# A change to a kernel

A Trainium2 kernel in Tile. Each change is traced through the code before it is run; then its result is given, and at the end why.

## The inputs

From the reference program:

~~~python
D_MODEL = 1024
BATCH = 1
SEQ = 256
DEPTH = 2
N_MIXERS = 3
GDN_DK = 128
GDN_DV = 128
GDN_HEADS = D_MODEL // GDN_DK
GDN_CONV = 4
GDN_CHUNK = 64
GDN_QK = GDN_HEADS * GDN_DK
GDN_V = GDN_HEADS * GDN_DV
GDN_IN = 2 * GDN_QK + 2 * GDN_V + 2 * GDN_HEADS
MOBA_DH = 128
MOBA_HEADS = D_MODEL // MOBA_DH
MOBA_BLOCK = 256
MOBA_TOPK = 3
MOBA_QBLOCK = 16
ROPE_THETA = 500000.0
ROPE_DIMS = MOBA_DH // 4
RET_DK = 256
RET_DV = 512
RET_HEADS = D_MODEL // RET_DK
RET_CHUNK = 128
XPOS_BASE = 10000.0
D_FF = ((8 * D_MODEL + 3 * 256 - 1) // (3 * 256)) * 256
DEEPNORM_ALPHA = (2 * DEPTH) ** 0.25
DEEPNORM_BETA = (8 * DEPTH) ** -0.25
LN_EPS = 1e-5
NORM_EPS = 1e-6
NEG_INF = -1e30
F32 = jnp.float32
kernel_name = 'hybrid_gdn_moba_retention_deepnorm'
_drawn_inputs = setup_inputs
def setup_inputs(seed: int = 0) -> dict:
    key = jax.random.key(seed)
    ks = jax.random.split(key, 24)
    n_a = len(range(0, DEPTH, N_MIXERS))
    n_b = len(range(1, DEPTH, N_MIXERS))
    n_c = len(range(2, DEPTH, N_MIXERS))
    def dense(k, shape, fan_in, gain=1.0):
        return jax.random.normal(k, shape, F32) * (gain * fan_in ** -0.5)
    def gain(k, shape):
        return 1.0 + 0.02 * jax.random.normal(k, shape, F32)
    x = jax.random.normal(ks[0], (BATCH, SEQ, D_MODEL), F32)
    a_w_in = dense(ks[1], (n_a, D_MODEL, GDN_IN), D_MODEL)
    a_conv = dense(ks[2], (n_a, GDN_CONV, 2 * GDN_QK + GDN_V), GDN_CONV)
    a_a_log = jnp.log(jax.random.uniform(ks[3], (n_a, GDN_HEADS), F32, 1.0, 16.0))
    dt = jnp.exp(jax.random.uniform(ks[4], (n_a, GDN_HEADS), F32, math.log(1e-3), math.log(1e-1)))
    a_dt_bias = dt + jnp.log(-jnp.expm1(-dt))
    a_norm_g = gain(ks[5], (n_a, GDN_DV))
    a_w_out = dense(ks[6], (n_a, GDN_V, D_MODEL), GDN_V, DEEPNORM_BETA)
    b_w_qkv = dense(ks[7], (n_b, D_MODEL, 3 * MOBA_HEADS * MOBA_DH), D_MODEL)
    b_w_out = dense(ks[8], (n_b, MOBA_HEADS * MOBA_DH, D_MODEL), MOBA_HEADS * MOBA_DH, DEEPNORM_BETA)
    c_w_in = dense(ks[9], (n_c, D_MODEL, 2 * RET_HEADS * RET_DK + 2 * RET_HEADS * RET_DV), D_MODEL)
    c_gn_g = gain(ks[10], (n_c, RET_HEADS * RET_DV))
    c_w_out = dense(ks[11], (n_c, RET_HEADS * RET_DV, D_MODEL), RET_HEADS * RET_DV, DEEPNORM_BETA)
    f_w13 = dense(ks[12], (DEPTH, D_MODEL, 2 * D_FF), D_MODEL)
    f_w2 = dense(ks[13], (DEPTH, D_FF, D_MODEL), D_FF, DEEPNORM_BETA)
    ln1_g = gain(ks[14], (DEPTH, D_MODEL))
    ln1_b = 0.02 * jax.random.normal(ks[15], (DEPTH, D_MODEL), F32)
    ln2_g = gain(ks[16], (DEPTH, D_MODEL))
    ln2_b = 0.02 * jax.random.normal(ks[17], (DEPTH, D_MODEL), F32)
    return {'x': x, 'a_w_in': a_w_in, 'a_conv': a_conv, 'a_a_log': a_a_log, 'a_dt_bias': a_dt_bias,
            'a_norm_g': a_norm_g, 'a_w_out': a_w_out, 'b_w_qkv': b_w_qkv, 'b_w_out': b_w_out,
            'c_w_in': c_w_in, 'c_gn_g': c_gn_g, 'c_w_out': c_w_out, 'f_w13': f_w13, 'f_w2': f_w2,
            'ln1_g': ln1_g, 'ln1_b': ln1_b, 'ln2_g': ln2_g, 'ln2_b': ln2_b}
def setup_inputs(seed=0):
    import zlib
    import numpy as np
    out = dict(_drawn_inputs(seed))
    spreads = {}
    factors = {'a_norm_g': 21.988}
    for name, (base, spread) in spreads.items():
        noise = np.random.default_rng([zlib.crc32(name.encode()), seed]).standard_normal(out[name].shape)
        drawn = base * np.exp(spread * noise) if base else spread * noise
        out[name] = jnp.asarray(drawn.astype(out[name].dtype))
    for name, factor in factors.items():
        out[name] = (out[name] * factor).astype(out[name].dtype)
    return out
~~~

## The kernel

This version passes the check below. Parts that the changes do not touch are left out, as marked.

~~~python
import math
from contextlib import ExitStack
import numpy as np
import concourse.bass as bass
import concourse.tile as tile
from concourse import mybir
from concourse._compat import with_exitstack
F32 = mybir.dt.float32
F32R = mybir.dt.float32r
AF = mybir.ActivationFunctionType
OP = mybir.AluOpType
AX = mybir.AxisListType
P = 128
D = 1024
SEQ = 256
NT = SEQ // P
KT = D // P
H = 8
HC = 2 * H
DFF = 2816
NFF = DFF // P
ALPHA = 4.0 ** 0.25
SCALE = 128.0 ** -0.5
NEG = -1e30
WCOLS = 2048
NB8 = 9
DEBUG = True
NT2 = 6
NRAW = 3
# ... lines 30 to 37 stand in the diff
    nc = tc.nc
    cst = ctx.enter_context(tc.tile_pool(name="cst", bufs=1))
    wp = ctx.enter_context(tc.tile_pool(name="wp", bufs=1))
    big = ctx.enter_context(tc.tile_pool(name="big", bufs=1))
    wk = ctx.enter_context(tc.tile_pool(name="wk", bufs=2))
    psum = ctx.enter_context(tc.tile_pool(name="psum", bufs=1, space=bass.MemoryType.PSUM))
    dram = ctx.enter_context(tc.tile_pool(name="dram", bufs=1, space=bass.MemoryType.DRAM))
    ctx.enter_context(tc.manual_schedule())
    def b8(name, shape, dtype=F32):
        return big.tile(shape, dtype, tag="b8", name=name, bufs=NB8)
    def t2(name, shape=(P, 512)):
        return wk.tile(list(shape), F32, tag="t2", name=name, bufs=NT2)
    def bank(tag, name):
        return psum.tile([P, 512], F32, tag=tag, name=name, bufs=4)
    def quad(tag, name):
        return bank(tag, name).rearrange("p (a b) -> p a b", a=4)
    def act(out_, in_, func=AF.Copy, **kw):
        nc.scalar.activation(out_, in_, func, **kw)
    def tt(out_, a, b, op):
        nc.vector.tensor_tensor(out_, a, b, op=op)
    def stt(out_, a, s, b, op0, op1, **kw):
        nc.vector.scalar_tensor_tensor(out_, a, s, b, op0=op0, op1=op1, **kw)
    def split(hi, lo, src):
        act(hi, src)
        tt(lo, src, hi.bitcast(F32), OP.subtract)
    class Stream:
# ... lines 64 to 69 stand in the diff
            self.raw[i] = wp.tile([P, WCOLS], F32, tag="raw", name=f"raw{i}", bufs=NRAW)
            nc.sync.dma_start(self.raw[i], wst[i])
        def first(self, s):
            if s == 0:
                self.loaded = 1
# ... lines 75 to 103 stand in the diff
                del self.hi[self.freed], self.lo[self.freed]
                self.freed += 1
    ws = Stream()
    threads = []
    def spawn(gen, wait=0):
        threads.append([gen, wait])
    ticks = [0]
    def DBG(*a):
        if DEBUG:
# ... lines 113 to 119 stand in the diff
                try:
                    t[1] += next(t[0])
                except StopIteration:
                    threads.remove(t)
                    break
    done = set()
    def until(*names):
        n = 0
        while not done.issuperset(names):
            tick()
            n += 1
        if n:
            DBG(f"until {names}: {n} idle ticks")
    def drain():
        while threads:
            tick()
    def proj_w(ps, chunk, f, nf):
        w = nf * P
        hi, lo = (c.rearrange("p (k c) -> p k c", c=w) for c in chunk)
        c = slice(f * P, (f + 1) * P)
        n = 0
        for k in range(KT):
# ... lines 142 to 148 stand in the diff
        n = 0
        for j, ch in enumerate(chunks):
            hi, lo = (c.rearrange("p (k c) -> p k c", c=512) for c in ch)
            for k in range(4):
# ... lines 153 to 160 stand in the diff
        oh, ol = ot
        for n in range(2):
            c = slice(n * 512, (n + 1) * 512)
# ... lines 164 to 170 stand in the diff
            lnt[row] = load_gb(row), b8(f"h{row}", [P, 2, D]), b8(f"y{row}", [P, 2, D])
        gb, hnew, yy = lnt[row]
# ... lines 173 to 217 stand in the diff
                            bass.AP(tensor=lnp.tensor, offset=lnp.offset + 2 * row * D, ap=[[0, P], [1, 2 * D]]))
        return gb
    def new_acc(name):
        return [[bank("A", f"{name}{t}{n}") for n in range(2)] for t in range(2)]
    xraw = b8("xraw", [P, KT, SEQ])
    for s in range(4):
        nc.sync.dma_start(xraw[:, 2 * s:2 * s + 2], xT[:, 2 * s:2 * s + 2])
        ws.first(s)
    wg = cst.tile([P, KT, 16], F32, name="wg")
    nc.sync.dma_start(wg, wgate)
    ws.load()
    al = cst.tile([P, 2, H], F32, name="al")
    nc.sync.dma_start(al[:, 0], bass.AP(tensor=alog.tensor, offset=alog.offset, ap=[[0, P], [1, H]]))
    nc.sync.dma_start(al[:, 1], bass.AP(tensor=dtb.tensor, offset=dtb.offset, ap=[[0, P], [1, H]]))
    cw = cst.tile([P, 24, 4], F32, name="cw")
    nc.sync.dma_start(cw, conv)
    ws.load()
    ng = cst.tile([P, 1], F32, name="ng")
    nc.sync.dma_start(ng, normg)
    rp = cst.tile([32, 2, SEQ], F32, name="rp")
    nc.sync.dma_start(rp, rope)
    gbT = cst.tile([P, 4, 2, KT], F32, name="gbT")
    nc.sync.dma_start(gbT, lnpT)
    ones = cst.tile([P, P], F32, name="ones")
    nc.gpsimd.memset(ones, 1.0)
    ident = cst.tile([P, P], F32, name="ident")
    nc.gpsimd.affine_select(ident, ones, pattern=[[-1, P]], compare_op=OP.is_equal, fill=0.0, base=0,
                            channel_multiplier=1)
    upper = cst.tile([P, P], F32, name="upper")
    nc.gpsimd.affine_select(upper, ones, pattern=[[1, P]], compare_op=OP.is_ge, fill=0.0, base=0,
                            channel_multiplier=-1)
    cmask = cst.tile([P, 2 * P], F32, name="cmask")
    nc.gpsimd.memset(cmask, 0.0)
    nc.gpsimd.affine_select(cmask[:, P:], cmask[:, P:], pattern=[[-1, P]], compare_op=OP.is_ge, fill=NEG,
                            base=0, channel_multiplier=1)
    m16T = cst.tile([P, P], F32, name="m16T")
    nc.gpsimd.memset(m16T, 0.0)
    for b in range(4):
        nc.gpsimd.memset(m16T[32 * b:32 * b + 16, 32 * b + 16:32 * b + 32], 1.0)
# ... lines 257 to 269 stand in the diff
    e2f = e2.rearrange("p h c -> p (h c)")
    bB = cst.tile([P, 16], F32, name="bB")
    big_t = {}
    X = b8("X", [P, HC, P])
    V = b8("V", [P, HC, P])
    xB = cst.tile([P, 16, 16], F32, name="xB")
    def gates():
        pg = bank("A", "pgate")
        for k in range(KT):
# ... lines 279 to 285 stand in the diff
        nc.tensor.transpose(pg2[:, 128:256], m16T, ident)
        nc.vector.tensor_copy(mask16, pg2[:, 128:256])
        ba = cst.tile([P, 2, H, 2], F32, name="ba")
        nc.vector.tensor_copy(ba, pg2[:, :32].rearrange("p (c s h) -> p s h c", c=2, s=2))
        gt = cst.tile([P, 5, H, 2], F32, name="gt")
        act(gt[:, 0], ba[:, 0], AF.Exp, scale=-1.0)
        xa = gt[:, 1]
        tt(xa, ba[:, 1], al[:, 1, :, None].to_broadcast([P, H, 2]), OP.add)
        act(gt[:, 2], xa, AF.Abs)
        act(gt[:, 2], gt[:, 2], AF.Exp, scale=-1.0)
        ea = cst.tile([P, H], F32, name="ea")
        act(ea, al[:, 0], AF.Exp)
        nc.vector.tensor_scalar(gt[:, 0], gt[:, 0], 1.0, None, op0=OP.add)
        nc.vector.reciprocal(beta, gt[:, 0])
        nc.vector.tensor_scalar(gt[:, 3], gt[:, 2], 2.0, None, op0=OP.add)
        nc.vector.reciprocal(gt[:, 3], gt[:, 3])
        tt(gt[:, 2], gt[:, 2], gt[:, 3], OP.mult)
        tt(gt[:, 3], gt[:, 2], gt[:, 2], OP.mult)
        nc.vector.tensor_scalar(gt[:, 4], gt[:, 3], 1.0 / 15, 1.0 / 13, op0=OP.mult, op1=OP.add)
        for m in (11, 9, 7, 5, 3, 1):
            tt(gt[:, 4], gt[:, 4], gt[:, 3], OP.mult)
            nc.vector.tensor_scalar(gt[:, 4], gt[:, 4], 1.0 / m, None, op0=OP.add)
        stt(gt[:, 4], gt[:, 4], 2.0, gt[:, 2], OP.mult, OP.mult)
# ... lines 309 to 315 stand in the diff
        nc.tensor.matmul(pc[:, 16:32], ones, ggf, start=True, stop=True)
        nc.vector.tensor_copy(gc, pc[:, 0:16].rearrange("p (h c) -> p h c", c=2))
# ... lines 318 to 324 stand in the diff
        nc.vector.tensor_copy(stT, pst[:32, :P])
        d1 = dram.tile([32, P], F32, name="d1")
        nc.gpsimd.dma_start(d1, stT)
        grow = big_t["grow"] = b8("grow", [P, HC, P])
        nc.gpsimd.dma_start(grow.rearrange("p a b -> p (a b)"),
                            bass.AP(tensor=d1.tensor, offset=d1.offset + 16 * P, ap=[[0, P], [1, HC * P]]))
        for b in range(8):
            nc.gpsimd.dma_start(bB[16 * b:16 * b + 16], bass.AP(tensor=d1.tensor, offset=d1.offset + 16 * b,
                                                               ap=[[P, 16], [1, 16]]))
        dT = big_t["dT"] = b8("dT", [P, HC, P])
        gcb = gc.rearrange("p h c -> p (h c)")[:, :, None]
# ... lines 336 to 342 stand in the diff
        for t in (X, V, xB):
            nc.gpsimd.memset(t, 0.0)
    def conv_silu(dst, ps, ft0, name):
# ... lines 346 to 356 stand in the diff
            nc.tensor.transpose(ps[:, i], src[:, i // 2, (i % 2) * P:(i % 2 + 1) * P], ident)
        return ps
    def sumsq(ps, ss, j, name):
        for i in range(4):
            sq = wk.tile([P, P], F32, tag="sq", name=f"sq{name}{i}")
            act(sq, ps[:, i], AF.Square, accum_out=ss[:, 4 * j + i:4 * j + i + 1])
    kT = b8("kT", [P, H, SEQ])
    ssk = cst.tile([P, HC], F32, name="ssk")
    ssq = cst.tile([P, HC], F32, name="ssq")
    nk = cst.tile([P, HC], F32, name="nk")
    eq = cst.tile([P, HC], F32, name="eq")
# ... lines 368 to 392 stand in the diff
            spawn(inverse(), 5)
    def inverse():
        DBG("inverse")
        gdT = big_t["gdT"]
        nc.vector.tensor_scalar(nk, ssk, 1e-6, None, op0=OP.add)
        nc.gpsimd.tensor_tensor(nk, nk, phalf, op=OP.pow)
        done.add("nk")
# ... lines 400 to 406 stand in the diff
        nc.vector.tensor_scalar(cB[:, 0], diag, 1e-6, None, op0=OP.add)
        nc.vector.reciprocal(cB[:, 0], cB[:, 0])
        tt(cB[:, 0], cB[:, 0], bB, OP.mult)
        nc.vector.tensor_scalar(cB[:, 1], cB[:, 0], -1.0, None, op0=OP.mult)
        tt(gB, gB, cB[:, 1, None, :].to_broadcast([P, 16, 16]), OP.mult)
        nc.vector.tensor_copy(xB.rearrange("p a b -> p (a b)")[:, 0:256:17], cB[:, 0])
        tB = cst.tile([P, 256], F32, name="tB")
        for i in range(1, 16):
# ... lines 415 to 421 stand in the diff
        dX = dram.tile([8, HC, 16, 16], F32, name="dX")
        dXT = dram.tile([8, HC, 16, 16], F32, name="dXT")
# ... lines 424 to 472 stand in the diff
            nc.tensor.matmul(ps[:, i], lhs[:, i], rhs[:, i], start=True, stop=True)
        return ps
    def queries(j, ps):
        if j == 0:
# ... lines 477 to 492 stand in the diff
            nc.vector.tensor_scalar(eq, ssq, 1e-6, 128.0 * 1e-6, op0=OP.add, op1=OP.mult)
    def values(j, ps):
# ... lines 495 to 505 stand in the diff
    ms = cst.tile([P, 3, 2, H], F32, name="ms")
    eqv = eq.rearrange("p (h c) -> p c h", c=2)
    oT = {}
    def core(G):
        hs = slice(4 * G, 4 * G + 4)
        Vv, Av, nvv = (t.rearrange("p (h c) t -> p c h t", c=2) for t in (V, big_t["aT"], big_t["nv"]))
        k1, q1 = kT[:, hs, P:], big_t["qT"][:, hs, P:]
        if "oc" not in big_t:
            big_t["oc"] = b8("oc", [P, 2, D])
        oc = big_t["oc"]
        def sb(name, ps):
            t = t2(f"{name}{G}", (P, 4, P))
            act(t, ps)
# ... lines 519 to 550 stand in the diff
            oT["oTh"] = b8("oTh", [P, KT, SEQ], F32R)
# ... lines 552 to 572 stand in the diff
    ci = 0
    for which in (keys, queries, values):
        for j in range(4):
            ch = ws.get(ci)
            ps = bank("P", f"pc{ci}").rearrange("p (a b) -> p a b", a=2)
            for f in range(2):
                proj_w(ps[:, f], ch, f, 2)
                if ci == 0 and f == 0:
                    spawn(gates())
            ws.free()
            ci += 1
            spawn(which(j, ps))
    for G in range(2):
        ch = [ws.get(ci + i) for i in range(2)]
        for t in range(2):
            pz = bank("P", f"pz{G}{t}")
            proj_x(pz, ch, t)
            spawn(gate_out(G, t, pz))
        ws.free(2)
        ci += 2
    xres = b8("xres", [P, 2, D])
    nc.sync.dma_start(xres, xtok)
# ... lines 595 to 608 stand in the diff
        hts = {}
        def ht(f):
            if f // 4 not in hts:
                hts[f // 4] = b8(f"ht{li}_{f}", [P, 2, 4, SEQ], F32R)
            t = hts[f // 4]
            return t[:, 0, f % 4], t[:, 1, f % 4]
# ... lines 615 to 636 stand in the diff
        for t in range(2):
            until(("x", 2 * li, t))
            pg = bank("P", f"pg{li}{t}")
            proj_x(pg, [ws.get(ci), ws.get(ci + 1)], t)
            if t == 1:
                ws.free(2)
            pu = bank("P", f"pu{li}{t}")
            proj_x(pu, [ws.get(ci + 2), ws.get(ci + 3)], t)
            spawn(first(t, pg, pu))
        ws.free(2)
        ci += 4
        acc = new_acc(f"acc{li}")
        def ff(f):
            nonlocal ci
            ch = ws.get(ci)
            ps = bank("P", f"pf{li}{f}").rearrange("p (a b) -> p a b", a=2)
            for j in range(2):
                proj_w(ps[:, j], ch, j, 2)
            ws.free()
            ci += 1
            spawn(act_mul(f, ps))
        for p in range(7):
            ff(4 + 2 * p)
            ff(5 + 2 * p)
            ch = ws.get(ci)
            for k in range(2):
                for t in range(2):
                    until((f"ht{li}", t, 2 * p + k))
                    acc_out(acc, ht(2 * p + k), ch, k, t, p == 0 and k == 0, False)
            ws.free()
            ci += 1
        for f in range(18, 22):
            ff(f)
        for t in range(2):
            for f in range(14, 22):
                until((f"ht{li}", t, f))
                acc_out(acc, ht(f), ws.get(ci + (f - 14) // 2), f % 2, t, False, f == 21)
                if t == 1 and f % 2 == 1:
# ... lines 675 to 681 stand in the diff
        for G in range(2):
            until(("x", 1, t))
            pv = bank("P", f"pv{t}{G}")
            proj_x(pv, [ws.get(ci + 2 * G), ws.get(ci + 2 * G + 1)], t)
            act(vv[:, t, 512 * G:512 * G + 512], pv)
            if t == 1:
                ws.free(2)
    ci += 4
    aTh = b8("aTh", [P, KT, SEQ], F32R)
    aTl = b8("aTl", [P, KT, SEQ], F32R)
    def attention(h, ps):
        w = b8(f"at{h}", [P, 4, 512])
        qk, sw = (w[:, i].rearrange("p (a b) -> p a b", a=2) for i in range(2))
# ... lines 695 to 731 stand in the diff
        ch = ws.get(ci)
        ps = bank("P", f"pqk{h}").rearrange("p (a b) -> p a b", a=2)
        for j in range(2):
            proj_w(ps[:, j], ch, j, 2)
# ... lines 736 to 742 stand in the diff
    k = w.shape[0] // P
    return w[:, c0:c0 + cols].reshape(k, P, cols).transpose(1, 0, 2).reshape(P, k * cols)
def _weights(i):
    w = i["a_w_in"][0]
    ch = []
    for base in (1024, 0, 2048):
        ch += [_kchunk(w, base + 256 * j, 256) for j in range(4)]
    for g in range(2):
        ch += [_kchunk(w[512 * s:512 * s + 512], 3072 + 512 * g, 512) for s in range(2)]
    ch += [_kchunk(i["a_w_out"][0][256 * j:256 * j + 256], 0, D) for j in range(4)]
# ... lines 753 to 767 left out
    ch += ffn(0)
    w = i["b_w_qkv"][0]
    for g in range(2):
        ch += [_kchunk(w[512 * s:512 * s + 512], 2048 + 512 * g, 512) for s in range(2)]
    for h in range(H):
        ch.append(_kchunk(np.concatenate([w[:, h * P:(h + 1) * P], w[:, D + h * P:D + (h + 1) * P]], 1), 0, 256))
    ch += [_kchunk(i["b_w_out"][0][256 * j:256 * j + 256], 0, D) for j in range(4)]
    ch += ffn(1)
    return np.ascontiguousarray(np.stack(ch))
# ... lines 777 to 782 left out
def kernel(**inputs):
    import concourse.bacc as bacc
    from concourse.bass_utils import run_bass_kernel_spmd
# ... lines 786 to 788 left out
    arrays = {
        "xT": x.T.reshape(KT, P, SEQ).transpose(1, 0, 2),
        "xtok": x.reshape(2, P, D).transpose(1, 0, 2),
        "wst": _weights(i),
        "wgate": i["a_w_in"][0][:, 4096:].reshape(KT, P, 16).transpose(1, 0, 2),
# ... lines 794 to 798 left out
        "lnpT": lnp.reshape(4, 2, KT, P).transpose(3, 0, 1, 2),
# ... lines 800 to 809 left out
~~~

## The check

Each version is built for the chip and then run in the instruction-level simulator with its race detector on. The run must end, and the outputs must be finite and agree with the reference within bounds. A version can fail by a data race, a semaphore race, a deadlock, NaN or inf, wrong values, a read of memory that it has not written, or a refusal by the build. The simulator fills memory that was never written with NaN and refuses most reads of bytes that still belong to an earlier tile. Tile gives a tile its slot at its first write; tiles of one tag take their slots in the order in which the code first writes them, while other ready work may be reordered; a deadlock over slots is found when the kernel is built.

## Change 1, to the kernel above

~~~diff
--- before.py
+++ after.py
@@ -30,8 +30,7 @@
 NHL = 4
 NPIECE = 4
 NCHUNK = 102
-LN_W0 = 3
-LN_W1 = 3
+LEAD = 2.5
 @with_exitstack
 def trunk_kernel(ctx: ExitStack, tc: tile.TileContext, xT, xtok, wst, wgate, conv, alog, dtb,
                  normg, lnp, lnpT, rope, out):
@@ -64,6 +63,7 @@
         def __init__(self):
             self.raw, self.hi, self.lo = {}, {}, {}
             self.loaded = self.piece = self.freed = 0
+            self.late, self.odd = None, False
         def load(self):
             i = self.loaded
             self.loaded += 1
@@ -75,29 +75,37 @@
                 self.raw[0] = wp.tile([P, WCOLS], F32, tag="raw", name="raw0", bufs=NRAW)
             c = slice(s * WCOLS // 4, (s + 1) * WCOLS // 4)
             nc.sync.dma_start(self.raw[0][:, c], wst[0, :, c])
-        def step(self, n):
-            while n:
-                i, s = divmod(self.piece, NPIECE)
-                if i >= NCHUNK or i >= self.freed + NHL:
-                    return
-                while self.loaded < NCHUNK and self.loaded <= i:
-                    self.load()
-                if s == 0:
-                    self.hi[i] = wp.tile([P, WCOLS], F32R, tag="hi", name=f"hi{i}", bufs=NHL)
-                    self.lo[i] = wp.tile([P, WCOLS], F32R, tag="lo", name=f"lo{i}", bufs=NHL)
-                w = WCOLS // NPIECE
-                c = slice(s * w, (s + 1) * w)
-                split(self.hi[i][:, c], self.lo[i][:, c], self.raw[i][:, c])
-                self.piece += 1
-                n -= 1
-                if s == NPIECE - 1:
-                    del self.raw[i]
-                    while self.loaded < NCHUNK and self.loaded <= i + NRAW:
-                        self.load()
+        def flush(self):
+            if self.late:
+                lo, raw, hi = self.late
+                tt(lo, raw, hi.bitcast(F32), OP.subtract)
+                self.late = None
+        def piece1(self):
+            i, s = divmod(self.piece, NPIECE)
+            if i >= NCHUNK or i >= self.freed + NHL:
+                return self.flush()
+            if s == 0:
+                self.hi[i] = wp.tile([P, WCOLS], F32R, tag="hi", name=f"hi{i}", bufs=NHL)
+                self.lo[i] = wp.tile([P, WCOLS], F32R, tag="lo", name=f"lo{i}", bufs=NHL)
+            w = WCOLS // NPIECE
+            c = slice(s * w, (s + 1) * w)
+            act(self.hi[i][:, c], self.raw[i][:, c])
+            self.flush()
+            self.late = self.lo[i][:, c], self.raw[i][:, c], self.hi[i][:, c]
+            self.piece += 1
+            if s == 0 and self.loaded < NCHUNK and self.loaded < i + NRAW:
+                self.load()
+        def tick(self):
+            self.odd = not self.odd
+            if self.odd or self.piece < (self.freed + LEAD) * NPIECE:
+                self.piece1()
         def get(self, i):
             while self.piece < (i + 1) * NPIECE:
                 assert i < self.freed + NHL, (i, self.freed)
-                self.step(1)
+                DBG("late chunk", i)
+                self.piece1()
+            if self.piece == (i + 1) * NPIECE:
+                self.flush()
             return self.hi[i], self.lo[i]
         def free(self, n=1):
             for _ in range(n):
@@ -113,7 +121,7 @@
             print(ticks[0], *a)
     def tick():
         ticks[0] += 1
-        ws.step(1)
+        ws.tick()
         for t in list(threads):
             t[1] -= 1
             while t[1] <= 0:
@@ -142,7 +150,7 @@
             for a, b in ((hi, xTh), (hi, xTl), (lo, xTh)):
                 nc.tensor.matmul(ps, a[:, k, c], b[:, k], start=(n == 0), stop=(n == 3 * KT - 1))
                 n += 1
-            if k % 4 == 3:
+            if k % 2 == 1:
                 tick()
     def proj_x(ps, chunks, t):
         ts = slice(t * P, (t + 1) * P)
@@ -153,8 +161,7 @@
                 for a, b in ((xTh, hi), (xTl, hi), (xTh, lo)):
                     nc.tensor.matmul(ps, a[:, 4 * j + k, ts], b[:, k], start=(n == 0), stop=(n == 3 * KT - 1))
                     n += 1
-                if k % 2 == 1:
-                    tick()
+                tick()
     def acc_out(acc, ot, chunk, k, t, first, last):
         ts = slice(t * P, (t + 1) * P)
         hi, lo = (c.rearrange("p (k c) -> p k c", c=D) for c in chunk)
@@ -164,7 +171,7 @@
             nc.tensor.matmul(acc[t][n], oh[:, ts], hi[:, k, c], start=first, stop=False)
             nc.tensor.matmul(acc[t][n], ol[:, ts], hi[:, k, c], start=False, stop=False)
             nc.tensor.matmul(acc[t][n], oh[:, ts], lo[:, k, c], start=False, stop=last)
-        tick()
+            tick()
     lnt = {}
     def layer_norm(t, acc, hres, row, outp=None):
         if t == 0:
@@ -173,45 +180,52 @@
         y = yy[:, t]
         mv = wk.tile([P, 8], F32, tag="lnmv", name=f"lnmv{row}{t}", bufs=4)
         st = wk.tile([P, 2, 6], F32, tag="lnst", name=f"lnst{row}{t}", bufs=2)
-        for n in range(2):
-            c = slice(n * 512, (n + 1) * 512)
+        halves = [slice(0, 512), slice(512, 1024)]
+        for n, c in enumerate(halves):
             stt(y[:, c], (lnt[hres][1] if hres in lnt else xres)[:, t, c], ALPHA, acc[t][n], OP.mult, OP.add)
             nc.vector.bn_stats(st[:, n], y[:, c])
         nc.vector.bn_aggr(mv[:, 0:2], st)
         nc.vector.tensor_scalar(mv[:, 2:3], mv[:, 1:2], 1e-5, None, op0=OP.add)
         nc.gpsimd.tensor_tensor(mv[:, 3:4], mv[:, 2:3], nhalf[:, 0:1], op=OP.pow)
         if outp is not None:
-            for n in range(2):
-                c = slice(n * 512, (n + 1) * 512)
+            for c in halves:
                 stt(y[:, c], y[:, c], mv[:, 0:1], gb[:, 0, c], OP.subtract, OP.mult)
-            for n in range(2):
-                c = slice(n * 512, (n + 1) * 512)
+            for c in halves:
                 stt(hnew[:, t, c], y[:, c], mv[:, 3:4], gb[:, 1, c], OP.mult, OP.add)
                 nc.sync.dma_start(outp[t * P:(t + 1) * P, c], hnew[:, t, c])
             return
+        nc.gpsimd.tensor_tensor(mv[:, 4:5], mv[:, 0:1], mv[:, 3:4], op=OP.mult)
+        nc.gpsimd.tensor_tensor(mv[:, 5:6], mv[:, 4:5], minus1, op=OP.mult)
         ts = slice(t * P, (t + 1) * P)
-        stt(mv[:, 4:5], mv[:, 0:1], -1.0, mv[:, 3:4], OP.mult, OP.mult)
-        yield LN_W0
+        yield 7
+        for c in halves:
+            act(y[:, c], y[:, c], AF.Identity, scale=mv[:, 3:4], bias=mv[:, 5:6])
+        yield 2
+        ps, xf = {}, {}
         for n in range(2):
-            c = slice(n * 512, (n + 1) * 512)
-            act(y[:, c], y[:, c], AF.Identity, scale=mv[:, 3:4], bias=mv[:, 4:5])
-        yield LN_W1
+            ps[n] = quad("P", f"lnT{row}{t}{n}")
+            for j in range(4):
+                nc.tensor.transpose(ps[n][:, j], y[:, n * 512 + j * P:n * 512 + (j + 1) * P], ident)
+            yield 1
         for n in range(2):
-            ps = quad("P", f"lnT{row}{t}{n}")
-            for j in range(4):
-                nc.tensor.transpose(ps[:, j], y[:, n * 512 + j * P:n * 512 + (j + 1) * P], ident)
-            xf = t2(f"lnx{row}{t}{n}").rearrange("p (a b) -> p a b", a=4)
+            xf[n] = t2(f"lnx{row}{t}{n}").rearrange("p (a b) -> p a b", a=4)
             for j in range(4):
                 k = 4 * n + j
                 g, b = gbT[:, row, 0, k:k + 1], gbT[:, row, 1, k:k + 1]
                 if j % 2:
-                    act(xf[:, j], ps[:, j], AF.Identity, scale=g, bias=b)
+                    act(xf[n][:, j], ps[n][:, j], AF.Identity, scale=g, bias=b)
                 else:
-                    nc.vector.tensor_scalar(xf[:, j], ps[:, j], g, b, op0=OP.mult, op1=OP.add)
-            split(xTh[:, 4 * n:4 * n + 4, ts], xTl[:, 4 * n:4 * n + 4, ts], xf)
-        done.add(("x", row, t))
+                    nc.vector.tensor_scalar(xf[n][:, j], ps[n][:, j], g, b, op0=OP.mult, op1=OP.add)
+        yield 1
+        for n in range(2):
+            act(xTh[:, 4 * n:4 * n + 4, ts], xf[n])
+        yield 1
+        for n in range(2):
+            c = slice(4 * n, 4 * n + 4)
+            tt(xTl[:, c, ts], xf[n], xTh[:, c, ts].bitcast(F32), OP.subtract)
         nc.gpsimd.tensor_tensor(hnew[:, t], y, gb[:, 0], op=OP.mult)
         nc.gpsimd.tensor_tensor(hnew[:, t], hnew[:, t], gb[:, 1], op=OP.add)
+        done.add(("x", row, t))
     def load_gb(row):
         gb = b8(f"gb{row}", [P, 2, D])
         nc.scalar.dma_start(gb.rearrange("p a b -> p (a b)"),
@@ -257,13 +271,15 @@
     mask16 = cst.tile([P, P], F32, name="mask16")
     phalf = cst.tile([P, HC], F32, name="phalf")
     nc.gpsimd.memset(phalf, 0.5)
+    minus1 = cst.tile([P, 1], F32, name="minus1")
+    nc.gpsimd.memset(minus1, -1.0)
     nhalf = cst.tile([P, HC], F32, name="nhalf")
     nc.gpsimd.memset(nhalf, -0.5)
     xTh = big.tile([P, KT, SEQ], F32R, tag="xTh", name="xTh", bufs=1)
     xTl = big.tile([P, KT, SEQ], F32R, tag="xTl", name="xTl", bufs=1)
     for s in range(4):
         split(xTh[:, 2 * s:2 * s + 2], xTl[:, 2 * s:2 * s + 2], xraw[:, 2 * s:2 * s + 2])
-        ws.step(1)
+        ws.piece1()
     stage = cst.tile([P, 2, H, 2], F32, name="stage")
     beta, gc = stage[:, 0], stage[:, 1]
     e2 = cst.tile([P, H, 2], F32, name="e2")
@@ -279,7 +295,7 @@
             nc.tensor.matmul(pg[:16, :SEQ], wg[:, k], xraw[:, k], start=(k == 0), stop=(k == KT - 1))
         gsb = cst.tile([16, SEQ], F32, name="gsb")
         nc.vector.tensor_copy(gsb, pg[:16, :SEQ])
-        yield 1
+        yield 2
         pg2 = bank("A", "pgate2")
         for c in range(2):
             nc.tensor.transpose(pg2[:, 16 * c:16 * c + 16], gsb[:, c * P:(c + 1) * P], ident[:16, :16])
@@ -309,7 +325,7 @@
         stt(gt[:, 4], xa, 0.0, gt[:, 4], OP.max, OP.add)
         gg = cst.tile([P, H, 2], F32, name="gg")
         stt(gg, gt[:, 4], -1.0, ea[:, :, None].to_broadcast([P, H, 2]), OP.mult, OP.mult)
-        yield 5
+        yield 10
         ggf = gg.rearrange("p h c -> p (h c)")
         pc = bank("A", "pcum")
         nc.tensor.matmul(pc[:, 0:16], upper, ggf, start=True, stop=True)
@@ -318,7 +334,7 @@
         tt(e2, pc[:, 16:32].rearrange("p (h c) -> p h c", c=2), gc, OP.subtract)
         act(e2, e2, AF.Exp)
         done.add("e2")
-        yield 1
+        yield 2
         pst = bank("A", "pstage")
         nc.tensor.transpose(pst[:32, :P], stage.rearrange("p a h c -> p (a h c)"), ident)
         stT = cst.tile([32, P], F32, name="stT")
@@ -336,7 +352,7 @@
         nc.gpsimd.tensor_tensor(dT, grow, gcb.to_broadcast([P, HC, P]), op=OP.subtract)
         nc.gpsimd.affine_select(dT, dT, pattern=[[0, HC], [1, P]], compare_op=OP.is_ge, fill=NEG, base=0,
                                 channel_multiplier=-1)
-        yield 7
+        yield 16
         act(dT, dT, AF.Exp)
         act(grow, grow, AF.Exp)
         done.add("decay")
@@ -346,11 +362,18 @@
         y = t2(f"cy{name}", (P, 2, SEQ))
         for f in range(2):
             act(y[:, f], ps[:, f], AF.Copy, scale=cw[:, ft0 + f, 3:4])
+        yield 2
         for f in range(2):
             w = cw[:, ft0 + f]
             for s in (1, 2, 3):
                 stt(y[:, f, s:], ps[:, f, :SEQ - s], w[:, 3 - s:4 - s], y[:, f, s:], OP.mult, OP.add)
+            yield 2
+        yield 1
         act(dst, y, AF.Silu)
+        yield 2
+    def wait(*names):
+        while not done.issuperset(names):
+            yield 1
     def to_tokens(src, name):
         ps = quad("A", f"pt{name}")
         for i in range(4):
@@ -368,25 +391,27 @@
     kd0 = cst.tile([P, H, P], F32, name="kd0")
     dG = dram.tile([8, HC, 16, 16], F32, name="dG")
     def keys(j, ps):
-        conv_silu(kT[:, 2 * j:2 * j + 2], ps, 8 + 2 * j, f"k{j}")
-        yield 4
-        while "e2" not in done:
-            yield 1
+        yield from conv_silu(kT[:, 2 * j:2 * j + 2], ps, 8 + 2 * j, f"k{j}")
+        yield from wait("e2")
         pt = to_tokens(kT[:, 2 * j:2 * j + 2], f"k{j}")
+        yield 2
         sumsq(pt, ssk, j, f"k{j}")
         for i in range(2):
             act(kd0[:, 2 * j + i], pt[:, 2 * i], scale=e2f[:, 4 * j + 2 * i:4 * j + 2 * i + 1])
-        while "decay" not in done:
-            yield 1
+        yield from wait("decay")
         if j == 0:
             big_t["gdT"] = b8("gdT", [P, HC, P])
         pg = quad("A", f"gram{j}")
         for i in range(4):
             kc = kT[:, 2 * j + i // 2, (i % 2) * P:(i % 2 + 1) * P]
             nc.tensor.matmul(pg[:, i], kc, kc, start=True, stop=True)
+        yield 2
         gdT = big_t["gdT"]
         tt(gdT[:, 4 * j:4 * j + 4], pg, big_t["dT"][:, 4 * j:4 * j + 4], OP.mult)
+        done.add(("gd", j))
         if j == 3:
+            yield from wait(("gd", 0), ("gd", 1), ("gd", 2))
+            yield 1
             for b in range(8):
                 q = nc.gpsimd if b % 2 else nc.sync
                 q.dma_start(dG[b].rearrange("a j i -> j a i"), gdT[16 * b:16 * b + 16, :, 16 * b:16 * b + 16])
@@ -400,7 +425,7 @@
         gB = cst.tile([P, 16, 16], F32, name="gB")
         nc.sync.dma_start(gB.rearrange("p a b -> p (a b)"),
                           bass.AP(tensor=dG.tensor, offset=dG.offset, ap=[[256, P], [1, 256]]))
-        yield 3
+        yield 6
         xBT = cst.tile([P, 16, 16], F32, name="xBT")
         cB = cst.tile([P, 2, 16], F32, name="cB")
         diag = gB.rearrange("p a b -> p (a b)")[:, 0:256:17]
@@ -415,7 +440,7 @@
             t3 = tB[:, :i * i].rearrange("p (a b) -> p a b", a=i)
             tt(t3, xB[:, :i, :i].rearrange("p j c -> p c j"), gB[:, None, :i, i].to_broadcast([P, i, i]), OP.mult)
             nc.vector.tensor_reduce(xB[:, i, :i], t3, axis=AX.X, op=OP.add)
-            if i % 4 == 3:
+            if i % 2 == 1:
                 yield 1
         nc.vector.tensor_copy(xBT, xB.rearrange("p a b -> p b a"))
         yield 1
@@ -424,49 +449,56 @@
         for q, d, s in ((nc.sync, dX, xB), (nc.gpsimd, dXT, xBT)):
             q.dma_start(bass.AP(tensor=d.tensor, offset=d.offset, ap=[[256, P], [1, 256]]),
                         s.rearrange("p a b -> p (a b)"))
-        yield 2
+        yield 4
         for q, d, dst in ((nc.sync, dX, X), (nc.gpsimd, dXT, V)):
             for b in range(8):
                 r = slice(16 * b, 16 * b + 16)
                 q.dma_start(dst[r, :, r], d[b].rearrange("a i c -> i a c"))
-        yield 4
+        yield 7
         DBG("doubling")
         for lv in (16, 32, 64):
-            ys = {}
-            yield 1
-            for j in range(4):
-                s = slice(4 * j, 4 * j + 4)
-                py = mm4("A", f"py{lv}{j}", gdT[:, s], X[:, s])
-                ys[j] = t2(f"ys{lv}{j}", (P, 4, P))
-                if lv == 16:
-                    tt(ys[j], py, mask16[:, None, :].to_broadcast([P, 4, P]), OP.mult)
-                else:
-                    act(ys[j], py)
-            yield 1
-            for j in range(4):
-                s = slice(4 * j, 4 * j + 4)
-                if lv == 64:
-                    pz = mm4("A", f"pz{lv}{j}", ys[j], V[:, s])
-                    act(V[0:64, s, 64:128], pz[0:64, :, 64:128], scale=-1.0)
-                else:
-                    pz = mm4("A", f"pz{lv}{j}", V[:, s], ys[j])
+            ys, pz = {}, {}
+            for h in range(2):
+                py = {}
+                for j in (2 * h, 2 * h + 1):
+                    sl = slice(4 * j, 4 * j + 4)
+                    py[j] = mm4("A", f"py{lv}{j}", gdT[:, sl], X[:, sl])
+                yield 1
+                for j in py:
+                    ys[j] = t2(f"ys{lv}{j}", (P, 4, P))
                     if lv == 16:
-                        tt(X[:, s], X[:, s], pz, OP.subtract)
+                        tt(ys[j], py[j], mask16[:, None, :].to_broadcast([P, 4, P]), OP.mult)
+                    else:
+                        act(ys[j], py[j])
+            for h in range(2):
+                for j in (2 * h, 2 * h + 1):
+                    sl = slice(4 * j, 4 * j + 4)
+                    pz[j] = mm4("A", f"pz{lv}{j}", *((ys[j], V[:, sl]) if lv == 64 else (V[:, sl], ys[j])))
+                yield 1
+                for j in (2 * h, 2 * h + 1):
+                    sl = slice(4 * j, 4 * j + 4)
+                    if lv == 64:
+                        act(V[0:64, sl, 64:128], pz[j][0:64, :, 64:128], scale=-1.0)
+                    elif lv == 16:
+                        tt(X[:, sl], X[:, sl], pz[j], OP.subtract)
                     else:
                         for b in (0, 64):
-                            nc.vector.tensor_scalar(X[b + 32:b + 64, s, b:b + 32], pz[b + 32:b + 64, :, b:b + 32],
-                                                    -1.0, None, op0=OP.mult)
+                            nc.vector.tensor_scalar(X[b + 32:b + 64, sl, b:b + 32],
+                                                    pz[j][b + 32:b + 64, :, b:b + 32], -1.0, None, op0=OP.mult)
+            yield 1
             if lv == 64:
                 break
-            yield 1
-            for j in range(4):
-                s = slice(4 * j, 4 * j + 4)
-                pv = quad("A", f"pv{lv}{j}")
-                for i in range(4):
-                    nc.tensor.transpose(pv[:, i], X[:, 4 * j + i], ident)
-                act(V[:, s], pv)
-        spawn(core(0), 2)
-        spawn(core(1), 3)
+            for h in range(2):
+                pv = {}
+                for j in (2 * h, 2 * h + 1):
+                    pv[j] = quad("A", f"pv{lv}{j}")
+                    for i in range(4):
+                        nc.tensor.transpose(pv[j][:, i], X[:, 4 * j + i], ident)
+                yield 1
+                for j in pv:
+                    act(V[:, 4 * j:4 * j + 4], pv[j])
+        spawn(core(0), 1)
+        spawn(core(1), 2)
     def mm4(tag, name, lhs, rhs):
         ps = quad(tag, name)
         for i in range(4):
@@ -477,16 +509,17 @@
             big_t["qT"] = b8("qT", [P, H, SEQ])
             big_t["aT"] = b8("aT", [P, HC, P])
         qT, aT, dT, grow = (big_t[n] for n in ("qT", "aT", "dT", "grow"))
-        conv_silu(qT[:, 2 * j:2 * j + 2], ps, 2 * j, f"q{j}")
-        yield 4
-        sumsq(to_tokens(qT[:, 2 * j:2 * j + 2], f"q{j}"), ssq, j, f"q{j}")
+        yield from conv_silu(qT[:, 2 * j:2 * j + 2], ps, 2 * j, f"q{j}")
+        pt = to_tokens(qT[:, 2 * j:2 * j + 2], f"q{j}")
         pa = quad("A", f"pa{j}")
         for i in range(4):
             c = slice((i % 2) * P, (i % 2 + 1) * P)
             nc.tensor.matmul(pa[:, i], kT[:, 2 * j + i // 2, c], qT[:, 2 * j + i // 2, c], start=True, stop=True)
+        yield 2
+        sumsq(pt, ssq, j, f"q{j}")
         tt(aT[:, 4 * j:4 * j + 4], pa, dT[:, 4 * j:4 * j + 4], OP.mult)
         if j == 3:
-            yield 1
+            yield 2
             g1 = grow.rearrange("p (h c) t -> p h c t", c=2)[:, :, 1]
             nc.gpsimd.tensor_tensor(kT[:, :, P:], kT[:, :, P:], g1, op=OP.mult)
             nc.gpsimd.tensor_tensor(qT[:, :, P:], qT[:, :, P:], g1, op=OP.mult)
@@ -495,11 +528,10 @@
         if j == 0:
             big_t["nv"] = b8("nv", [P, HC, P])
         vt = t2(f"vt{j}", (P, 2, SEQ))
-        conv_silu(vt, ps, 16 + 2 * j, f"v{j}")
-        yield 4
-        while "nk" not in done:
-            yield 1
+        yield from conv_silu(vt, ps, 16 + 2 * j, f"v{j}")
+        yield from wait("nk")
         pt = to_tokens(vt, f"v{j}")
+        yield 2
         for i in range(4):
             act(big_t["nv"][:, 4 * j + i], pt[:, i], scale=nk[:, 4 * j + i:4 * j + i + 1])
         done.add(("nv", j))
@@ -519,32 +551,41 @@
             return t
         def fin(c, ps):
             o = oc[:, c, 512 * G:512 * G + 512].rearrange("p (h d) -> p h d", h=4)
-            nc.vector.tensor_copy(o, ps)
+            act(o, ps)
             for i in range(4):
                 sq = wk.tile([P, P], F32, tag="sq", name=f"so{G}{c}{i}")
                 act(sq, o[:, i], AF.Square, accum_out=ms[:, 0, c, 4 * G + i:4 * G + i + 1])
+            yield 3
             stt(ms[:, 1, c, hs], ms[:, 0, c, hs], 1.0 / 128, eqv[:, c, hs], OP.mult, OP.add)
             nc.gpsimd.tensor_tensor(ms[:, 2, c, hs], ms[:, 1, c, hs], nhalf[:, :4], op=OP.pow)
-        while not done.issuperset((("nv", 2 * G), ("nv", 2 * G + 1))):
-            yield 1
+        yield from wait(("nv", 2 * G), ("nv", 2 * G + 1))
         DBG("core", G)
-        u0 = sb("u0", mm4("A", f"pu0{G}", Vv[:, 0, hs], nvv[:, 0, hs]))
-        yield 2
-        s1 = sb("s1", mm4("A", f"ps1{G}", kd0[:, hs], u0))
+        pu = mm4("A", f"pu0{G}", Vv[:, 0, hs], nvv[:, 0, hs])
+        yield 1
+        u0 = sb("u0", pu)
+        yield 2
+        ps1 = mm4("A", f"ps1{G}", kd0[:, hs], u0)
         po0 = mm4("A", f"po0{G}", Av[:, 0, hs], u0)
+        yield 1
+        s1 = sb("s1", ps1)
+        spawn(fin(0, po0), 1)
         yield 2
         pk = mm4("A", f"pk{G}", k1, s1)
+        yield 1
         r1 = t2(f"r1{G}", (P, 4, P))
         tt(r1, nvv[:, 1, hs], pk, OP.subtract)
-        fin(0, po0)
-        yield 2
-        u1 = sb("u1", mm4("A", f"pu1{G}", Vv[:, 1, hs], r1))
+        yield 2
+        pu = mm4("A", f"pu1{G}", Vv[:, 1, hs], r1)
+        yield 1
+        u1 = sb("u1", pu)
         yield 2
         po = quad("A", f"po1{G}")
         for i in range(4):
             nc.tensor.matmul(po[:, i], q1[:, i], s1[:, i], start=True, stop=False)
             nc.tensor.matmul(po[:, i], Av[:, 1, 4 * G + i], u1[:, i], start=False, stop=True)
-        fin(1, po)
+        yield 2
+        yield from fin(1, po)
+        yield 4
         done.add(f"core{G}")
     def gate_out(G, t, pz):
         if "oTh" not in oT:
@@ -552,21 +593,22 @@
             oT["oTl"] = b8("oTl", [P, KT, SEQ], F32R)
         sz = t2(f"sz{G}{t}")
         act(sz, pz, AF.Silu)
-        while f"core{G}" not in done:
-            yield 1
+        yield from wait(f"core{G}")
         yield 1
         oc = big_t["oc"]
         for i in range(4):
             h = 4 * G + i
             o = oc[:, t, h * P:(h + 1) * P]
             stt(o, o, ms[:, 2, t, h:h + 1], sz[:, i * P:(i + 1) * P], OP.mult, OP.mult)
-        yield 1
+        yield 3
         po = quad("P", f"poT{G}{t}")
         for i in range(4):
             nc.tensor.transpose(po[:, i], oc[:, t, (4 * G + i) * P:(4 * G + i + 1) * P], ident)
+        yield 1
         ts = slice(t * P, (t + 1) * P)
         oh = oT["oTh"][:, 4 * G:4 * G + 4, ts]
         act(oh, po, scale=ng[:, 0:1])
+        yield 1
         stt(oT["oTl"][:, 4 * G:4 * G + 4, ts], po, ng[:, 0:1], oh.bitcast(F32), OP.mult, OP.subtract)
         for i in range(4):
             done.add(("wo", t, 4 * G + i))
@@ -595,14 +637,16 @@
     def out_proj_norm(ot, hres, row, order, name):
         nonlocal ci
         acc = new_acc(name)
-        for t in range(2):
-            for k in order:
-                until((name, t, k))
-                ch = ws.get(ci + k // 2)
-                acc_out(acc, (ot[0][:, k], ot[1][:, k]), ch, k % 2, t, k == order[0], k == order[-1])
-                if t == 1 and k % 2 == 1:
+        for t, k in order:
+            until((name, t, k))
+            ch = ws.get(ci + k // 2)
+            acc_out(acc, (ot[0][:, k], ot[1][:, k]), ch, k % 2, t, k == 0, k == KT - 1)
+            if t == 1 and k % 2 == 1 and k < KT - 1:
+                while ws.freed < ci + k // 2 + 1 and (0, k) in order[:order.index((t, k))]:
                     ws.free()
-            spawn(layer_norm(t, acc, hres, row))
+            if k == KT - 1:
+                spawn(layer_norm(t, acc, hres, row))
+        ws.free(ci + 4 - ws.freed)
         ci += 4
     def ffn(li, hres, row, outp=None):
         nonlocal ci
@@ -615,22 +659,29 @@
         def first(t, pg, pu):
             sg = t2(f"sg{li}{t}")
             act(sg, pg, AF.Silu)
-            yield 1
+            yield 2
             tt(sg, sg, pu, OP.mult)
-            yield 2
+            yield 3
             ps = quad("P", f"pt{li}{t}")
             for j in range(4):
                 nc.tensor.transpose(ps[:, j], sg[:, j * P:(j + 1) * P], ident)
             ts = slice(t * P, (t + 1) * P)
-            split(hts[0][:, 0, :, ts], hts[0][:, 1, :, ts], ps)
+            yield 1
+            act(hts[0][:, 0, :, ts], ps)
+            yield 1
+            tt(hts[0][:, 1, :, ts], ps, hts[0][:, 0, :, ts].bitcast(F32), OP.subtract)
             for j in range(4):
                 done.add((f"ht{li}", t, j))
         def act_mul(f, ps):
             sg = t2(f"sgw{li}{f}", (P, SEQ))
             act(sg, ps[:, 0], AF.Silu)
+            yield 1
             tt(sg, sg, ps[:, 1], OP.mult)
+            yield 2
+            hh, hl = ht(f)
+            act(hh, sg)
             yield 1
-            split(*ht(f), sg)
+            tt(hl, sg, hh.bitcast(F32), OP.subtract)
             for t in range(2):
                 done.add((f"ht{li}", t, f))
         ht(0)
@@ -675,7 +726,7 @@
                     ws.free()
             spawn(layer_norm(t, acc, hres, row, outp=outp))
         ci += 4
-    out_proj_norm((oT["oTh"], oT["oTl"]), None, 0, list(range(KT)), "wo")
+    out_proj_norm((oT["oTh"], oT["oTl"]), None, 0, [(t, k) for t in range(2) for k in range(KT)], "wo")
     ffn(0, 0, 1)
     vv = b8("vv", [P, 2, D])
     for t in range(2):
@@ -695,37 +746,45 @@
         sw = sw[0:32]
         pm, pT = w[:, 2, :384], w[:, 3, :384]
         act(qk, ps)
+        yield 1
         nc.sync.dma_start(sw[0:16], qk[16:32])
         nc.sync.dma_start(sw[16:32], qk[0:16])
         tt(qk[0:32], qk[0:32], rp[:, 0, None, :].to_broadcast([32, 2, SEQ]), OP.mult)
-        yield 4
+        yield 5
         tt(sw, sw, rp[:, 1, None, :].to_broadcast([32, 2, SEQ]), OP.mult)
         tt(qk[0:32], qk[0:32], sw, OP.add)
         yield 3
         sc = bank("A", f"sc{h}")
         nc.tensor.matmul(sc[:, 0:128], qk[:, 0, 0:P], qk[:, 1, 0:P], start=True, stop=True)
         nc.tensor.matmul(sc[:, 128:384], qk[:, 0, P:], qk[:, 1], start=True, stop=True)
+        yield 1
         mx = wk.tile([P, 8], F32, tag="mx", name=f"mx{h}", bufs=4)
-        for n, (c, m) in enumerate(((slice(0, 128), cmask[:, P:]), (slice(128, 384), cmask))):
+        parts = slice(0, 128), slice(128, 384)
+        for n, (c, m) in enumerate(zip(parts, (cmask[:, P:], cmask))):
             nc.vector.tensor_tensor_reduce(pm[:, c], sc[:, c], m, 1.0, 0.0, OP.add, OP.max, mx[:, n:n + 1])
         nc.vector.tensor_scalar(mx[:, 2:4], mx[:, 0:2], -SCALE, None, op0=OP.mult)
-        for n, c in enumerate((slice(0, 128), slice(128, 384))):
+        yield 2
+        for n, c in enumerate(parts):
             act(pm[:, c], pm[:, c], AF.Exp, bias=mx[:, 2 + n:3 + n], scale=SCALE, accum_out=mx[:, 4 + n:5 + n])
         yield 2
         nc.vector.reciprocal(mx[:, 6:8], mx[:, 4:6])
-        for n, c in enumerate((slice(0, 128), slice(128, 384))):
+        for n, c in enumerate(parts):
             nc.vector.tensor_scalar(pm[:, c], pm[:, c], mx[:, 6 + n:7 + n], None, op0=OP.mult)
         yield 2
         pt = bank("A", f"pT{h}")
         for i in range(3):
             nc.tensor.transpose(pt[:, i * P:(i + 1) * P], pm[:, i * P:(i + 1) * P], ident)
+        yield 1
         act(pT, pt[:, :384])
         yield 2
         po = bank("A", f"po{h}")
         hd = slice(h * P, (h + 1) * P)
         nc.tensor.matmul(po[:, :256], vv[:, 0, hd], pT[:, 0:256], start=True, stop=False)
         nc.tensor.matmul(po[:, 128:256], vv[:, 1, hd], pT[:, 256:384], start=False, stop=True)
-        split(aTh[:, h], aTl[:, h], po[:, :256])
+        yield 1
+        act(aTh[:, h], po[:, :256])
+        yield 1
+        tt(aTl[:, h], po[:, :256], aTh[:, h].bitcast(F32), OP.subtract)
         for t in range(2):
             done.add(("bo", t, h))
     for h in range(H):
@@ -736,7 +795,7 @@
         ws.free()
         ci += 1
         spawn(attention(h, ps))
-    out_proj_norm((aTh, aTl), 1, 2, list(range(KT)), "bo")
+    out_proj_norm((aTh, aTl), 1, 2, [(0, k) for k in range(7)] + [(1, 0), (0, 7)] + [(1, k) for k in range(1, KT)], "bo")
     ffn(1, 2, 3, outp=out)
     drain()
 def _kchunk(w, c0, cols):
~~~

### Trace

1. The hunks in diff order.
- Constants: `LN_W0`/`LN_W1` removed, `LEAD = 2.5` added.
- `Stream`: `late`, `odd`, `flush`, `piece1` and `tick` replace `step`. Touches tags raw (3 slots), hi and lo (4 each).
- `tick`, `proj_w`, `proj_x`, `acc_out`: more ticks per matmul group.
- `layer_norm`: pool-engine bias, two P banks and two t2 tiles together, new yields.
- `minus1` added. `gates` gets longer yields.
- `conv_silu` becomes a generator, and `wait` is added.
- `keys`, `inverse`, `queries`, `values`, `core`, `fin`, `gate_out`: PSUM reads moved one or more ticks after their matmuls (tag A, P for `gate_out`).
- `out_proj_norm`: `order` becomes (t, k) pairs, with new frees.
- `first` and `act_mul`: splits delayed.
- `attention`: reads of sc, pT and po delayed.
- Final call: the "bo" order puts (1, 0) before (0, 7).

2. Stream, first trips. `first` and two `load` calls leave `loaded` = 3. Pieces 0 to 3 read `raw[0]`, and at i=0, s=0 the test 3 < 3 loads nothing. The subtract of chunk 0's piece 3 is emitted by `self.flush()` in `get(0)`; at piece 4 (i=1, s=0) `act` reads raw1, and only then does `self.load()` start raw3. Every reader of raw0 precedes raw3's first write. At a middle trip i=50, raw52 is loaded after chunk 49's last subtract. At i=99 the last chunk's raw, 101, is loaded; at i=100, `loaded` = 102 stops it.

3. Could a consumer take a lo tile before its last subtract? `get(i)` runs `piece1` until `piece >= 4(i+1)`. At equality it flushes; beyond equality, the next chunk's `piece1` already flushed. hi/lo slots: `i >= self.freed + NHL` stops chunk i until chunk i-4 has been freed. The test `if self.piece == (i + 1) * NPIECE` answers the question about lo.

4. Layer norm. `minus1` is memset before any layer norm starts. mv[:, 5] is -(mean*rstd), as the old `stt` gave in mv[:, 4]. Pool operands mv, `minus1`, gb and hnew are all in SBUF, so the ban on GpSimd touching PSUM is kept. `xTh` is written before `xTl` reads it, and `done.add(("x", row, t))` comes after both.

5. Keys and inverse. With the tiles written in separate threads, can dG be stored before gdT is complete? `yield from wait(("gd", 0), ("gd", 1), ("gd", 2))` stands before the DMAs, and j=3's own `tt` precedes it. dT is exponentiated after 2+10+2+16 = 30 ticks of `gates`, and `keys` waits on "decay". Queries first starts after five chunks of 8 ticks, which is 40.

6. `out_proj_norm` for "wo". The order is all of t=0, then t=1. Banks acc[0][0] and acc[0][1] hold two A banks while core(1) may still run; core needs two at once (ps1, po0), so 2+2 = 4. acc[1] is first written after (0, 7), and the `until` calls up to there need both cores. Frees: (1,1), (1,3) and (1,5) free one each, and the final `ws.free(ci + 4 - ws.freed)` frees one. The counts agree.

7. "bo" order: (0,0)..(0,6), (1,0), (0,7), (1,1)..(1,7). Flags: start at k=0 and stop at k=7 for each t, so accumulation itself is right. The question is the banks. `new_acc` uses `bank("A", ...)` with `bufs=4`, and attention's sc, pT and po use tag A too. After (1,0) all four accumulators have been written. Is attention 7 past its last A tile by then?

8. Tick count. A thread spawned at S runs the segment after cumulative yield Y at tick S+Y (S+1 for Y ≤ 1). Attention's yields are 1, 5, 3, 1, 2, 2, 2, 1, 2, 1, 1. Hence sc at 9, its reads at 10, exp at 12, normalise at 14, pT transposes at 16, pT read at 17, po matmuls at 19, hi read at 20, lo and `done` at 21.
`proj_w` ticks at k=1, 3, 5, 7, so 4 per call and 8 per head. With S7 = 0, S6 = -8, so head 6 is done at 13 and head 5 at 5.

9. Main thread after S7 = 0. `acc_out` ticks twice. (0,0) runs 0 to 2, and (0,5) ends at 12. (0,6) waits for `("bo", 0, 6)` until 13 and ends at 15. (1,0) has `("bo", 1, 0)` done long before. It writes acc[1][0] right after tick 15. Tick 16 emits pT7. The n=1 matmuls then write acc[1][1], and tick 17 emits `act(pT, pt[:, :384])`. Then (0,7) calls `until(("bo", 0, 7))`, whose tick 19 emits the matmuls into po7.

10. A-bank holders: acc[0][0], acc[0][1], acc[1][0], pT7; then acc[1][1] is the fifth and needs pT7's bank. The pT7 read does not depend on acc[1][1], so that bank can become free. po7 is next in first-write order and needs an A slot while all four are accumulators.

11. Who releases an accumulator? Its reader is `stt(y[:, c], ..., acc[t][n], ...)` in `layer_norm`. For t=0 that is spawned only after (0,7), and it reads sums whose last matmuls use `ot[0][:, 7]` = `aTh[:, 7]`. `aTh[:, 7]` is written by `act(aTh[:, h], po[:, :256])` from po7. So po7 waits for a bank of acc, and acc waits for po7. For t=1 the chain is the same, through (1,7). Reordering other ready work does not help: first writes of tag A follow the code, and acc[1][1] comes before po7.

12. Could hidden timing shift head 7 earlier? It would need po7 by tick 15, four ticks sooner. `get` calls no `tick`, and any `until` before (0,6) only waits for head 6, which trails nothing after head 7. The printed diff covers the loop's `ws.free()`, `ci += 1`, `spawn`. No tick is added. The old order wrote acc[1] only after (0,7), so at most two A banks were held while head 7 ran.

13. Remaining places. `fin(0, po0)` is spawned one tick on and reads po0 without needing later PE work. The queue order of A readers where `inverse` and `queries` overlap could be tight, but any trouble there would be of the same kind. The ffn splits set their `done` names after the low half, so consumers follow both writes.

14. Weighing: data order, flags and stream slots hold up in the printed code. The cycle between po7 and the four accumulators on tag A exists on every schedule and concerns slots, so it would be met while the kernel is being built, before any value is computed. The forecast is a deadlock.

Verdict before the run: it deadlocks (chance of passing: 4 in 100).

### Result

The version deadlocked.

~~~text
DeadlockException: Deadlock detected!
Tile po7_4943 (needed by I-4944, InstMatmult from kernel.py::782) is waiting for a slot of tag 'A' of pool 'psum' (bufs=4); all of that tag's slots are held by bo00_4820, bo01_4821, bo10_4822, bo11_4823.
Tile raw72_5029 (needed by I-5030, InstDMACopy from kernel.py::71) is waiting for a slot of tag 'raw' of pool 'wp' (bufs=3); all of that tag's slots are held by raw69_4808, raw70_4880, raw71_4984.
If the tiles on a line above must be live at the same time, raise bufs= for their tag or give some of them another tag.
  line 865, in kernel: with tile.TileContext(nc) as tc:
~~~

## Trying a fix

Steps 9 to 11 found it: `bo00` to `bo11` hold all four `A` banks, so `po7` waits, because (1, 0) precedes (0, 7). `raw72` is downstream: `raw69` awaits `hi69`, whose slot `hi65` keeps until (1, 1). Both `bo1` banks must follow `po7`; the order line supplies that.

~~~diff
--- before.py
+++ after.py
@@ -796,5 +796,5 @@
         ci += 1
         spawn(attention(h, ps))
-    out_proj_norm((aTh, aTl), 1, 2, [(0, k) for k in range(7)] + [(1, 0), (0, 7)] + [(1, k) for k in range(1, KT)], "bo")
+    out_proj_norm((aTh, aTl), 1, 2, [(t, k) for t in range(2) for k in range(KT)], "bo")
     ffn(1, 2, 3, outp=out)
     drain()
~~~

With (0, 7) first, `po7` is written and `aTh[:, 7]` and `aTl[:, 7]` are emitted before `acc[1]` takes a bank, so head 7 shares tag `A` with only two accumulators. Chunk 65 is then freed after (1, 1) and the raw slots move on. The "wo" call already got through with this order. What remains is a fault in the second feed-forward part or in values, which the build stop may have hidden. Chance of passing: 88 in 100.

The patched version passed the check.

The run confirms that the order was the fault; it was not made on a chip. The patch cures the deadlock and gives up the filler: (1, 0) no longer runs while head 7 is awaited. "Both `bo1` banks must follow `po7`" is too strong: with `bo10` alone ahead of it, a fourth slot remains. No other hunk was tested alone, and the other printed call already had this order.

## Why change 1 failed

Tiles of one tag take slots in the order of first writes, as the check's text states. A bank that every accumulator's release depends on must therefore get its slot before the accumulators have filled the tag. Before the change, the loop ran all of t=0 first, so the second pair of accumulators was first written only after head 7's last bank had been written and its readers emitted.

On a chip. The build stops while the instructions are being ordered, so no program exists and nothing reaches a chip.

The trace in hindsight. The forecast before the run was right. Steps 9 to 11 decided it, and the tick counts of steps 8 and 9 recount correctly.

Step 12 is false in "by tick 15, four ticks sooner". bo11 is first written after tick 16, so po7 at tick 16 would still find the fourth slot, and three ticks would do.

Step 13's "could be tight", about A readers where `inverse` and `queries` overlap, was a guess. The patched version leaves that code as it was and passes, which settles it for slots. The trace did not foresee the raw72 line.

To carry over. When a reordered accumulation loop opens more accumulator banks before the last producer has run, count the tag's slots in first-write order and check whether that producer still needs a slot of the same tag, on which every accumulator's release depends.
